# A change to a kernel

A Trainium2 kernel in raw Bass. Each change is traced through the code before it is run; then its result is given, and at the end why.

## The inputs

From the reference program:

~~~python
D_MODEL = 1024
BATCH = 1
SEQ = 256
DEPTH = 2
GRID_W = 64
ROPE_THETA = 10000.0
EPS = 1e-6
Q_BLOCK = 128
MLA_HEADS = 8
MLA_Q_LORA = 256
MLA_KV_LORA = 128
MLA_NOPE = 64
MLA_ROPE = 32
MLA_V = 64
MLA_QK = MLA_NOPE + MLA_ROPE
GQA_HEADS = 8
GQA_KV_HEADS = 2
GQA_HEAD_DIM = 64
POOL_WINDOWS = (2, 4, 8, 16)
POOL_GROUPS = 4
POOL_GROUP = 128
POOL_WIDTH = POOL_GROUPS * POOL_GROUP
N_BRANCH = 3
MLA_OUT = MLA_HEADS * MLA_V
GQA_OUT = GQA_HEADS * GQA_HEAD_DIM
D_FF = 2816
CONV_W = 3
IN_SIZES = (MLA_Q_LORA, MLA_KV_LORA, MLA_ROPE,
            GQA_HEADS * GQA_HEAD_DIM, GQA_KV_HEADS * GQA_HEAD_DIM, GQA_KV_HEADS * GQA_HEAD_DIM,
            POOL_WIDTH, N_BRANCH * D_MODEL)
IN_WIDTH = (MLA_Q_LORA + MLA_KV_LORA + MLA_ROPE
            + (GQA_HEADS + 2 * GQA_KV_HEADS) * GQA_HEAD_DIM
            + POOL_WIDTH + N_BRANCH * D_MODEL)
PLE_DIM = 256
HEAD_DIM = 64
DIFF_HEADS = 4
DSA_HEADS = 8
IDX_HEADS = 8
IDX_DIM = 64
TOPK_MAX = 256
N_GROUPS = 4
D_EXPERT = 256
def setup_inputs(seed=0):
    out = dict(first_inputs(seed))
    for name, value in second_inputs(seed + 1).items():
        if name != "x":
            out[name + "_2"] = value
    return out
def setup_inputs(seed=0):
    import zlib
    import numpy as np
    out = dict(_drawn_inputs(seed))
    spreads = {}
    factors = {'mla_q_norm_g': 2.944,
     'mla_q_head_g': 2.921,
     'mla_k_head_g': 2.713,
     'gqa_q_head_g': 3.018,
     'gqa_k_head_g': 2.96,
     'ffn_conv_b': 2.801,
     'diff_subln_g_2': 8.0,
     'ln1_g_2': 2.866,
     'ln1_b_2': 2.937,
     'b_route_group_2': 8.0,
     'b_route_expert_2': 8.0,
     'ln2_g_2': 3.539,
     'ln2_b_2': 3.038}
    for name, (base, spread) in spreads.items():
        noise = np.random.default_rng([zlib.crc32(name.encode()), seed]).standard_normal(out[name].shape)
        drawn = base * np.exp(spread * noise) if base else spread * noise
        out[name] = __import__('jax').numpy.asarray(drawn.astype(out[name].dtype))
    for name, factor in factors.items():
        out[name] = (out[name] * factor).astype(out[name].dtype)
    return out
~~~

## The kernel

This version passes the check below. Parts that the changes do not touch are left out, as marked.

~~~python
from contextlib import ExitStack
import numpy as np
import concourse.bass as bass
from concourse import mybir
F32 = mybir.dt.float32
F32R = mybir.dt.float32r
I32 = mybir.dt.int32
ACT = mybir.ActivationFunctionType
ALU = mybir.AluOpType
AX_X = mybir.AxisListType.X
P = 128
S = 256
T = S // P
D = 1024
KD = D // P
DEPTH = 2
EPS = 1e-6
LN_EPS = 1e-5
MLA_H, MLA_QL, MLA_KVL, NOPE, ROPE, MLA_V = 8, 256, 128, 64, 32, 64
MLA_QK = NOPE + ROPE
GQA_H, GQA_KV, HD = 8, 2, 64
POOL_WINDOWS = (2, 4, 8, 16)
POOL_G = 4
D_FF = 2816
FF_STEPS = D_FF // S
# ... lines 26 to 33 left out
ROT = HD // 4
# ... lines 35 to 47 left out
def later(value, i, per):
    return value if i is None else i * per + value
# ... lines 50 to 61 left out
        self.eng, self.done, self.n, self.i, self.per = eng, done, 0, None, 0
# ... lines 63 to 66 left out
    def enter(self, i, per):
        self.i, self.per, self.n0 = i, per, self.n
# ... lines 69 to 75 left out
        self.filled_s, self.drained_s, self.use = filled, drained, {}
        for name, lot in order:
            self.use[name] = (lot, count[lot])
            count[lot] += 1
    def claim(self, pe, name, i=None, per=0):
        self.wait_before(pe, name, i, per)
        return self.use[name][0]
    def filled(self, name):
        return self.filled_s[self.use[name][0]]
    def drained(self, name):
        return self.drained_s[self.use[name][0]]
    def wait_filled(self, eng, name, i=None, per=0):
        lot, n = self.use[name]
        eng.wait_ge(self.filled_s[lot], later(n + 1, i, per))
        return lot
    def wait_before(self, eng, name, i=None, per=0):
        lot, n = self.use[name]
        if n:
            eng.wait_ge(self.drained_s[lot], later(n, i, per))
    def wait_drained(self, eng, name, i=None, per=0):
        lot, n = self.use[name]
        eng.wait_ge(self.drained_s[lot], later(n + 1, i, per))
class Stream:
    def __init__(self, K, L, names, widths, ends, loads, turn, free_after, wide_from=None, fourth=None,
                 by_pool=()):
        self.K, self.L, self.names, self.width, self.ends = K, L, names, widths, ends
        self.turn_chunks, self.turn_used, self.turn_lots = turn
        self.free_after, self.fourth = free_after, fourth
        self.at = {n: j for j, n in enumerate(names) if n}
        self.loads = loads
        self.landed, self.ready, self.used, self.before = {}, {}, {}, {}
        self.raw_slot, self.raw_free = {}, {}
        slot, last, ready, used = [0] * (RING + 1), [None] * RING, 0, 0
# ... lines 109 to 136 left out
    def wait_used(self, eng, name, i=None):
        if name in self.ends:
            lot = self.L.use[self.ends[name]][0]
            self.L.wait_filled(eng, self.ends[name], i, self.turn_lots[lot])
        else:
            eng.wait_ge(self.K.sig["chunk_used"], later(self.used[name], i, self.turn_used))
    def may_load(self, sp, name, i=None):
# ... lines 144 to 146 left out
        K, r, n = self.K, self.slot(name), self.columns(name)
# ... lines 148 to 154 left out
    def split_lo(self, dve, name, i=None):
        K, r, n = self.K, self.slot(name), self.columns(name)
        dve.wait_ge(K.sig["hi_ready"], later(self.ready[name], i, self.turn_chunks))
        dve.tensor_tensor(K.lo[:, r, 0:n], self.raw(name)[:, 0:n], K.hi[:, r, 0:n].bitcast(F32),
                          ALU.subtract).then_inc(K.sig["lo_ready"], 1)
    def hi_to(self, act, name, n=0):
        while self.next_hi <= min(self.at[name] + n, len(self.names) - 1):
            if self.names[self.next_hi]:
                self.split_hi(act, self.names[self.next_hi])
            self.next_hi += 1
    def lo_to(self, dve, name, n=0):
        while self.next_lo <= min(self.at[name] + n, len(self.names) - 1):
            chunk = self.names[self.next_lo]
            if chunk and chunk not in self.by_pool:
                self.lo_in_order(dve, chunk, self.names[self.next_lo - 1] in self.by_pool)
            self.next_lo += 1
# ... lines 171 to 178 left out
        K, r = self.K, self.slot(name)
        pe.wait_ge(K.sig["lo_ready"], later(self.ready[name], i, self.turn_chunks))
        return K.hi[:, r, :], K.lo[:, r, :]
    def done(self, last, name):
        if name not in self.ends:
            last.then_inc(self.K.sig["chunk_used"], 1)
# ... lines 185 to 188 left out
class Core:
    def __init__(self, nc, ctx, A):
        self.nc, self.A = nc, A
        self.sig = Signals(nc, ctx)
# ... lines 193 to 198 left out
        self.ident = self.tile("ident", [P, P])
        self.rope = self.tile("rope", [P, T, 96])
        self.stat = self.tile("stat", [P, 256])
        self.floor = self.base
        self.ps = [ctx.enter_context(nc.psum_tensor(f"lot{n}", [P, 2, 512], F32)) for n in range(4)]
        self.landed = [self.sig[f"landed{r}"] for r in range(RING + 1)]
        self.filled = [self.sig[f"filled{n}"] for n in range(6)]
        self.drained = [self.sig[f"drained{n}"] for n in range(6)]
# ... lines 207 to 211 left out
    def over(self, name, shape, offset, dtype=F32):
        return self.nc.alloc_sbuf_tensor_at(name, shape, dtype, offset=offset)
def token_product(K, ST, pe, out, xT, name, start, stop, k0, kn, n, tiles=range(T), c0=0, cn=None, i=None):
    w = [v[:, 0:kn * n].rearrange("p (k c) -> p k c", k=kn) for v in ST.parts(pe, name, i)]
    cn = n if cn is None else cn
    for t in tiles:
        for k in range(kn):
            last = mm3(pe, out(t), [v[:, k0 + k, t * P:(t + 1) * P] for v in xT],
                       [v[:, k, c0:c0 + cn] for v in w], start and k == 0, stop and k == kn - 1)
    return last
def project(K, L, ST, pe, name, chunks, n, xT, kn=4, turned=()):
    lot = L.claim(pe, name)
    for c, chunk in enumerate(chunks):
        for half in turned[c:c + 1] if len(chunks) > 1 else turned:
            L.wait_drained(pe, half)
        last = token_product(K, ST, pe, lambda t: K.ps[lot][:, t, 0:n], xT, chunk, c == 0, c == len(chunks) - 1,
                             c * kn, kn, n)
        ST.done(last, chunk)
    last.then_inc(L.filled(name), 1)
def transpose_x(K, L, pe, src, names, normed=None):
    for half, name in enumerate(names):
        if normed is not None:
            pe.wait_ge(normed, half + 1)
        lot = L.claim(pe, name)
        dst = K.ps[lot][:, :, :].rearrange("p a b -> p (a b)").rearrange("p (k s) -> p k s", k=4)
        for kk in range(4):
            for t in range(T):
                last = pe.transpose(dst[:, kk, t * P:(t + 1) * P],
                                    src[:, t, (4 * half + kk) * P:(4 * half + kk + 1) * P], K.ident[:, :])
        last.then_inc(L.filled(name), 1)
def flat(ap):
    return ap.rearrange("p a b -> p (a b)")
def act_hi(K, L, act, name, dst, src=None):
    lot = L.wait_filled(act, name)
    act.activation(dst, flat(K.ps[lot][:, :, :]) if src is None else src(lot), ACT.Copy)\
       .then_inc(K.sig[f"hi_{name}"], 1)
def dve_lo(K, L, dve, name, dst, hi, src=None):
    lot = L.use[name][0]
    dve.wait_ge(K.sig[f"hi_{name}"], 1)
    dve.tensor_tensor(dst, flat(K.ps[lot][:, :, :]) if src is None else src(lot), hi.bitcast(F32),
                      ALU.subtract).then_inc(L.drained(name), 1)
class Attention:
    def __init__(self, K, L, tag, units, q, k, v, scale, p, pt, mask=None, out=None, norms=None):
        self.K, self.L, self.tag, self.units = K, L, tag, units
        self.norms = norms
        self.q, self.k, self.v, self.scale, self.mask = q, k, v, scale, mask
# ... lines 258 to 260 left out
    def lots(tag, units, then=None, begun=False, out=3):
        order = [] if begun else [(f"{tag}S0", 0), (f"{tag}S1", 1)]
# ... lines 263 to 270 left out
    def scores(self, pe, u):
        lot = self.L.claim(pe, f"{self.tag}S{u}")
# ... lines 273 to 278 left out
        last.then_inc(self.L.filled(f"{self.tag}S{u}"), 1)
    def pe(self, pe, then=None, begun=False):
        K, L, tag = self.K, self.L, self.tag
# ... lines 282 to 284 left out
        for u in range(self.units):
# ... lines 286 to 291 left out
            self.pe_turn(pe, u).then_inc(L.filled(f"{tag}T{u}"), 1)
            L.wait_drained(pe, f"{tag}T{u}")
            L.claim(pe, f"{tag}O{u}")
            self.pe_out(pe, u).then_inc(L.filled(f"{tag}O{u}"), 1)
    def turn_probs(self, pe, u):
        pe.wait_ge(self.K.sig[f"{self.tag}_probs"], u + 1)
        self.L.claim(pe, f"{self.tag}T{u}")
        self.pe_turn(pe, u).then_inc(self.L.filled(f"{self.tag}T{u}"), 1)
    def outputs(self, pe, u):
        self.L.wait_drained(pe, f"{self.tag}T{u}")
        self.L.claim(pe, f"{self.tag}O{u}")
        self.pe_out(pe, u).then_inc(self.L.filled(f"{self.tag}O{u}"), 1)
    def turned(self, act, u, last_out=None):
# ... lines 305 to 308 left out
    def normalise(self, dve, link, u):
        K = self.K
        sums = K.stat[:, 200:208].rearrange("p (b n) -> p b n", b=2)
        inv = K.stat[:, 220:224]
# ... lines 313 to 319 left out
        self.weigh(dve, link, u, inv).then_inc(K.sig[f"{self.tag}_probs"], 1)
# ... lines 321 to 337 left out
    def copy_turned(self, act):
        src, dst = (a.rearrange("p (h c q) -> p h c q", h=2, c=T)
# ... lines 340 to 358 left out
    def weigh(self, dve, link, u, inv):
        p = self.p[:, u % 2, :].rearrange("p (h t k) -> p h t k", h=2, t=T)
        inv = inv.rearrange("p (h t) -> p h t", h=2).unsqueeze(3).to_broadcast([P, 2, T, S])
# ... lines 362 to 364 left out
    def exps(self, act, u, last_turned=None):
        K, L, tag = self.K, self.L, self.tag
        sums = K.stat[:, 200:208].rearrange("p (b n) -> p b n", b=2)
# ... lines 368 to 371 left out
        lot = L.use[f"{tag}S{u}"][0]
        p = self.p[:, u % 2, :].rearrange("p (n k) -> p n k", n=4)
        s = p if self.mask is not None else flat(K.ps[lot][:, :, :]).rearrange("p (n k) -> p n k", n=4)
        for n in range(4):
            k = self.keys[n % T]
            last = act.activation(p[:, n, 0:k], s[:, n, 0:k], ACT.Exp, bias=neg[:, u % 2, n:n + 1],
                                  scale=self.norms(u)[:, n // T, n % T:n % T + 1] if self.norms is not None else
# ... lines 379 to 381 left out
    def act(self, act, then=None, begun=False):
        K, L, tag = self.K, self.L, self.tag
        def turned(u):
# ... lines 385 to 401 left out
    def maxima(self, dve, link, u, last_turned=None):
        K, L, tag = self.K, self.L, self.tag
        neg = K.stat[:, 208:216].rearrange("p (b n) -> p b n", b=2)
        top = K.stat[:, 216:220]
        lot = L.wait_filled(dve, f"{tag}S{u}")
# ... lines 407 to 431 left out
    def dve(self, dve, link, then=None, begun=False):
        K, L, tag = self.K, self.L, self.tag
        sums = K.stat[:, 200:208].rearrange("p (b n) -> p b n", b=2)
        inv = K.stat[:, 220:224]
        def normalise(u):
# ... lines 437 to 443 left out
            self.weigh(dve, link, u, inv).then_inc(K.sig[f"{tag}_probs"], 1)
# ... lines 445 to 456 left out
def ffn_chunks(steps):
    names = ["G0", "U0", None]
    for e in range(1, steps):
        names += [f"G{e}", f"U{e}", f"D{e - 1}"]
    return names + [f"D{steps - 1}"]
def ffn_ends(steps):
    return {f"U{e}": f"H{e}" for e in range(steps)} | {f"D{e}": f"Y{e}t1" for e in range(steps)}
def ffn_lots(steps):
# ... lines 465 to 471 stand in the diff
    with eng.Fori(0, turns) as i:
        if enter:
            enter(i)
        step(1, i)
        step(2, i)
    if leave:
        leave(turns)
# ... lines 479 to 496 left out
def ffn_pe(K, L, ST, pe, steps, xT, h):
    def hidden(e, i=None):
        lot = L.claim(pe, f"H{e}", i, 1)
# ... lines 500 to 506 left out
        last.then_inc(L.filled(f"H{e}"), 1)
    def down(e, i=None):
        pe.wait_ge(K.sig["h_lo"], later(e + 1, i, 2))
        for t in range(T):
# ... lines 511 to 515 left out
                               [v[:, k, n * 512:(n + 1) * 512] for v in w], k == 0, k == T - 1)
            last.then_inc(L.filled(f"Y{e}t{t}"), 1)
    hidden(0)
    def step(e, i):
        hidden(e + 1, i)
# ... lines 521 to 527 stand in the diff
    def step(e, i):
        first(e, i)
        ST.split_hi(act, f"U{e + 1}", i)
        second(e, i)
        ST.split_hi(act, f"D{e}", i)
        high(e, i)
        if e + 2 < steps:
# ... lines 535 to 545 stand in the diff
           .then_inc(K.sig["h_lo"], 1)
    def sums(e, i):
        for t in range(T):
            L.wait_filled(dve, f"Y{e}t{t}", i, 2)
            L.wait_before(dve, f"Y{e}t{t}", i, 2)
            add(e, i, t).then_inc(L.drained(f"Y{e}t{t}"), 1)
    def step(e, i):
        first(e, i)
        ST.split_lo(dve, f"U{e + 1}", i)
        second(e, i)
        if e > 0:
            sums(e - 1, i)
        ST.split_lo(dve, f"D{e}", i)
        low(e, i)
        if e + 2 < steps:
# ... lines 561 to 581 stand in the diff
    stats = K.stat[:, 176:200].rearrange("p (t c n) -> p t c n", t=T, c=2)
    for t in range(T):
        last = dve.bn_stats(stats[:, t, c, :], K.x[:, t, c * 512:(c + 1) * 512])
    link(last)
def moments(K, dve, link):
    stats = K.stat[:, 176:200].rearrange("p (t c n) -> p t c n", t=T, c=2)
    both = K.stat[:, 226:230].rearrange("p (t n) -> p t n", t=T)
    for t in range(T):
        last = dve.bn_aggr(both[:, t, :], stats[:, t, :, :])
    link(last)
    return both[:, :, 0:1], both[:, :, 1:2]
def root_act(K, act, tag):
    act.activation(K.stat[:, 232:233], K.ident[:, 0:1], ACT.Sqrt).then_inc(K.sig["table_in"], 1)
    act.wait_ge(K.sig[f"{tag}_var"], 1)
    act.activation(K.stat[:, 2:4], K.stat[:, 0:2], ACT.Sqrt).then_inc(K.sig[f"{tag}_root"], 1)
def rms_dve(K, dve, link, tag, out, gain):
    mean, var = moments(K, dve, link)
    inv = K.stat[:, 0:T].unsqueeze(2)
    link(dve.tensor_tensor(inv, mean, mean, ALU.mult))
    link(dve.tensor_tensor(inv, inv, var, ALU.add))
    dve.tensor_scalar(inv, inv, EPS, None, ALU.add).then_inc(K.sig[f"{tag}_var"], 1)
    dve.wait_ge(K.sig[f"{tag}_root"], 1)
    link(dve.reciprocal(K.stat[:, 0:T], K.stat[:, 2:4]))
    dve.wait_ge(K.sig[f"{tag}_gain"], 16)
    for h in range(2):
        for t in range(T):
            c = slice(h * 512, (h + 1) * 512)
# ... lines 609 to 614 stand in the diff
    if len(ap.shape) == 3:
        return ap.unsqueeze(3).to_broadcast([P, T, h, d])
    return ap.unsqueeze(1).unsqueeze(1).to_broadcast([P, T, h, d])
def rotate(dve, link, x, half, cos, sin, tmp, h):
    x1, x2 = x[:, :, :, 0:half], x[:, :, :, half:2 * half]
# ... lines 620 to 629 left out
class OneTiles:
    def __init__(self, K):
        K.base = K.floor
        o = {}
        def tile(name, shape, dtype=F32):
            o[name] = K.base
            return K.tile("one_" + name, shape, dtype)
        def over(name, shape, at, dtype=F32, off=0):
            return K.over("one_" + name, shape, o[at] + off, dtype)
# ... lines 639 to 649 stand in the diff
        self.mqT = tile("mqT", [P, MLA_H, S])
        self.mkT = tile("mkT", [P, MLA_H, S])
        self.gqT = tile("gqT", [P, GQA_H // 2, S])
        self.gkT = tile("gkT", [P, GQA_KV, S])
        self.gT_hi = over("gT_hi", [P, 4, S], "gqT", F32R)
# ... lines 655 to 657 left out
        self.tmp = tile("tmp", [P, T, D])
# ... lines 659 to 667 left out
        self.h_hi = over("h_hi", [P, 2, 2, S], "p", F32R)
        self.h_lo = over("h_lo", [P, 2, 2, S], "p", F32R, 4 * KB)
        self.pt = tile("pt", [P, D])
        self.colrows = over("colrows", [P, 2, P], "pt")
        self.conv = over("conv", [P, 2, 2, S], "tmp")
        self.rows = tile("rows", [P, 704])
        self.cols = tile("cols", [P, 2, 92])
def block_one(K, M, layer):
    nc, A, sig, st = K.nc, K.A, K.sig, K.stat
    names = ONE_CHUNKS + ffn_chunks(FF_STEPS)
    order = [("xT0", 0), ("xT1", 1), ("lat", 2), ("gkv", 3), ("gq", 0), ("cT", 1), ("q0", 2), ("q1", 3), ("kv0", 0),
             ("kv1", 1), ("pool", 2), ("cols", 3), ("g4", 0), ("mix", 1), ("g5", 2), ("py", 3), ("g2", 0), ("gqT", 1),
             ("gkT", 2), ("g3", 3), ("gaS0", 0), ("gaS1", 1)]
    order += [(f"g{g}t{t}", 5) for g in (0, 1) for t in range(T)]
    order += [(f"b{b}{c}t{t}", 5) for b in "pg" for c in range(2) for t in range(T)]
# ... lines 683 to 690 stand in the diff
                by_pool=())
    K.h = M.conv[:, 1, :, :]
    hT = (M.hT_hi, M.hT_lo)
    group = GQA_H // GQA_KV
    ga = Attention(K, L, "ga", GQA_H // 2,
# ... lines 696 to 699 left out
                   scale=HD ** -0.5, p=M.p, pt=M.pt, out=(M.gT_hi, M.gT_lo),
                   norms=lambda u: st[:, 16:36].rearrange("p (t h) -> p h t", t=T)[:, 2 * u:2 * u + 2, :])
    ma = Attention(K, L, "ma", MLA_H // 2,
# ... lines 703 to 705 left out
                   scale=MLA_QK ** -0.5, p=M.p, pt=M.pt, out=(M.mT_hi, M.mT_lo),
                   norms=lambda u: st[:, 80:96].rearrange("p (t h) -> p h t", t=T)[:, 2 * u:2 * u + 2, :])
    merged = M.tmp
# ... lines 709 to 742 left out
    with nc.Block() as block:
        @block.sync
        def _(sp):
            sp.dma_start(M.gain[:, :], A["attn_norm_g"][layer].partition_broadcast(P)).then_inc(sig["n1_gain"], 16)
            for name in ONE_CHUNKS:
                ST.may_load(sp, name)
                src = source(name)
                sp.dma_start(ST.raw(name)[:, 0:ST.columns(name)].rearrange("p (k c) -> p k c", k=src.shape[1]),
                             src).then_inc(ST.arrived(name), 16)
                if name == "gkv":
# ... lines 753 to 756 left out
                          .then_inc(sig["rows"], 16)
                        c += n
                    for r0, r1, c, src in ((0, 44, 0, A["ffn_conv_w"][layer][0]), (44, 88, 0, A["ffn_conv_w"][layer][1]),
                                           (88, 92, 0, A["pool_scale"][layer]), (0, 44, 1, A["ffn_conv_w"][layer][2]),
# ... lines 761 to 767 stand in the diff
        def _(pe):
            transpose_x(K, L, pe, M.tmp, ("xT0", "xT1"), sig["n1_normed"])
            project(K, L, ST, pe, "lat", ("lat0", "lat1"), LATENT, hT, turned=("xT0", "xT1"))
            project(K, L, ST, pe, "gkv", ("gkv",), 2 * GQA_KV * HD, hT, kn=KD)
            project(K, L, ST, pe, "gq", ("gq0", "gq1"), 512, hT)
# ... lines 773 to 778 left out
            last.then_inc(L.filled("cT"), 1)
            L.wait_drained(pe, "cT")
            cT = (M.cT_hi, M.cT_lo)
            for name, chunk, n, k0, kn in (("q", "uq", MLA_H * MLA_QK, 0, 2), ("kv", "ukv", MLA_H * 2 * HD, 2, 1)):
                for t in range(T):
                    lot = L.claim(pe, f"{name}{t}")
                    for bank in range(2):
                        c0, cn = bank * 512, min(512, n - bank * 512)
                        last = token_product(K, ST, pe, lambda t: K.ps[lot][:, bank, 0:cn], cT, chunk, True, True,
                                             k0, kn, n, tiles=(t,), c0=c0, cn=cn)
                    last.then_inc(L.filled(f"{name}{t}"), 1)
# ... lines 790 to 793 left out
            pe.transpose(K.ps[lot][:, 1, 0:88], M.colrows[0:88, 1, :], K.ident[0:88, 0:88])\
              .then_inc(L.filled("cols"), 1)
# ... lines 796 to 804 left out
            last.then_inc(L.filled("mix"), 1)
# ... lines 806 to 813 left out
            last.then_inc(L.filled("py"), 1)
            project(K, L, ST, pe, "g2", ("g2a", "g2b"), 512, hT)
            def turn(name, src, pairs):
# ... lines 817 to 821 left out
                last.then_inc(L.filled(name), 1)
            def turn_heads(name, src, half):
# ... lines 824 to 830 left out
                last.then_inc(L.filled(f"{name}{half}"), 1)
            def gate_half(g, t, c):
# ... lines 833 to 837 left out
                if c == 1:
                    last.then_inc(L.filled(f"g{g}t{t}"), 1)
                elif t == 1:
                    ST.done(last, chunk)
            def branch_tile(name, t, xT):
                L.claim(pe, f"{name}t{t}")
                token_product(K, ST, pe, lambda t: K.ps[3][:, 1, :], xT, name, True, True, 0, 4, 512, tiles=(t,))\
                    .then_inc(L.filled(f"{name}t{t}"), 1)
# ... lines 846 to 857 left out
            L.wait_drained(pe, "py")
# ... lines 859 to 881 left out
            branch_tile("bp0", 0, oTp)
            ga.outputs(pe, 3)
            turn_heads("mkT", M.k, 1)
            branch_tile("bp0", 1, oTp)
# ... lines 886 to 889 left out
            branch_tile("bp1", 0, oTp)
            ma.outputs(pe, 0)
            branch_tile("bp1", 1, oTp)
# ... lines 893 to 895 left out
            branch_tile("bg0", 0, gT)
            ma.outputs(pe, 1)
            branch_tile("bg0", 1, gT)
            ma.turn_probs(pe, 2)
            branch_tile("bg1", 0, gT)
            ma.outputs(pe, 2)
            ma.turn_probs(pe, 3)
# ... lines 903 to 920 stand in the diff
            def sigmoid(g):
                lot = L.wait_filled(act, f"g{g}")
                act.activation(M.gates[:, :, g * 512:(g + 1) * 512], K.ps[lot][:, :, :], ACT.Sigmoid)\
                   .then_inc(L.drained(f"g{g}"), 1)
            def root(name, cols):
                act.wait_ge(sig[f"{name}_var"], 1)
                act.activation(st[:, cols], st[:, cols], ACT.Sqrt).then_inc(sig[f"{name}_root"], 1)
            def take(name, dst, part=None, rows=P):
                lot = L.wait_filled(act, name)
                src = flat(K.ps[lot][:, :, :])[0:rows, :] if part is None else part(K.ps[lot])
                act.activation(dst, src, ACT.Copy).then_inc(L.drained(name), 1)
# ... lines 932 to 936 left out
            L.wait_drained(act, "lat")
# ... lines 938 to 966 left out
            L.wait_drained(act, "cols")
            lot = L.wait_filled(act, "py")
            for g in range(POOL_G):
                last = act.activation(M.oTp_hi[:, g, :], flat(K.ps[lot][:, :, :])[:, g * S:(g + 1) * S], ACT.Copy,
                                      scale=M.cols[:, 0, 88 + g:89 + g])
# ... lines 972 to 1005 left out
            for u, after in enumerate(("bg0", "bg1", "bm0", None)):
                if u < 3:
                    ma.exps(act, u + 1, "gaT3" if u == 0 else None)
                ma.turned(act, u, "gaO3" if u == 0 else None)
                if u < 3:
                    ma.act_out(act, u)
                if after:
                    ST.hi_to(act, after)
# ... lines 1014 to 1027 stand in the diff
                    act.wait_ge(sig["h_lo"], later(e, i, 2))
                lot = L.wait_filled(act, f"H{e}", i, 1)
                for b in range(2):
                    for f in range(2):
                        at = 22 * b + f + 2 * true_step(e, i)
                        last = act.activation(M.conv[:, b, f, :], K.ps[lot][:, b, f * S:(f + 1) * S], ACT.Identity,
                                              scale=M.cols[:, 0, bass.ds(44 + at, 1)],
                                              bias=M.cols[:, 1, bass.ds(44 + at, 1)])
                last.then_inc(sig["middle"], 1)
# ... lines 1037 to 1044 stand in the diff
            def take(name, dst, part=None, rows=P):
                lot = L.wait_filled(dve, name)
                src = flat(K.ps[lot][:, :, :])[0:rows, :] if part is None else part(K.ps[lot])
                dve.tensor_copy(dst, src).then_inc(L.drained(name), 1)
            def mul(out, a, b):
                return dve.tensor_tensor(out, a, b, ALU.mult)
# ... lines 1051 to 1109 left out
            lot = L.wait_filled(dve, "cols")
            dve.tensor_copy(M.cols[:, :, 0:88], K.ps[lot][:, :, 0:88])
            dve.tensor_copy(M.cols[:, 0, 88:92], K.ps[lot][:, 0, 88:92]).then_inc(L.drained("cols"), 1)
# ... lines 1113 to 1144 left out
            last.then_inc(L.drained("py"), 1)
# ... lines 1146 to 1151 left out
            def branch_tile(name, b, c, t):
                L.wait_filled(dve, f"{name}{c}t{t}")
                gate = M.gates[:, t, b * D + c * 512:b * D + (c + 1) * 512]
                out = merged[:, t, c * 512:(c + 1) * 512]
                if name == "bp":
                    mul(out, K.ps[3][:, 1, :], gate).then_inc(L.drained(f"{name}{c}t{t}"), 1)
                    return
                mul(gate, K.ps[3][:, 1, :], gate).then_inc(L.drained(f"{name}{c}t{t}"), 1)
# ... lines 1160 to 1200 left out
            ST.lo_to(dve, "bg1")
            branch_tile("bg", 1, 0, 1)
            ma.normalise(dve, link, 3)
            branch_tile("bg", 1, 1, 0)
            ma.dve_out(dve, 2)
            ST.lo_to(dve, "bm0")
# ... lines 1207 to 1235 stand in the diff
                dve.wait_ge(sig["middle"], later(e + 1, i, 2))
                for tap in (0, 2):
                    for b in range(2):
                        for f in range(2):
                            at = 22 * b + f + 2 * true_step(e, i)
                            u, c = K.ps[lot][:, b, f * S:(f + 1) * S], M.conv[:, b, f, :]
                            src, dst = (u[:, 0:S - 1], c[:, 1:S]) if tap == 0 else (u[:, 1:S], c[:, 0:S - 1])
                            w = M.cols[:, tap // 2, bass.ds(at, 1)]
                            last = dve.scalar_tensor_tensor(dst, src, w, dst, ALU.mult, ALU.add)
                    if tap == 0:
                        link(last)
                last.then_inc(L.drained(f"H{e}"), 1)
            def product(e, i):
                dve.wait_ge(sig["silu"], later(e + 1, i, 2))
                dve.tensor_tensor(K.h, M.conv[:, 0, :, :], K.h, ALU.mult).then_inc(sig["h_full"], 1)
# ... lines 1251 to 1258 stand in the diff
TWO_CHUNKS = ["iq0", "iq1", "ik", "dq0", "dq1", "dk0", "dk1", "sq0", "sq1", "sk0", "sk1", "dv0", "dv1", "sv0", "sv1",
              "g0a", "g0b", "g1a", "g1b", "g2a", "g2b", "g3a", "g3b", "bs0", "bs1", "bd0", "bd1",
              "wo00", "wo01", "wo10", "wo11", "route", "pg00", "pg01", "pg10", "pg11", "wple"]
N_ROUTE = N_G + N_E
TWO_WIDTHS = {"ik": KD * (HD + IDX_H), "route": KD * N_ROUTE}
TWO_ENDS = {"ik": "ik", "wo01": "wo0", "wo11": "wo1", "route": "rt", "pg01": "pg0", "pg11": "pg1", "wple": "pl1"}
# ... lines 1265 to 1267 left out
class TwoTiles:
    def __init__(self, K):
        K.base = K.floor
# ... lines 1271 to 1274 left out
        def over(name, shape, at, dtype=F32, off=0):
            return K.over("two_" + name, shape, o[at] + off, dtype)
        KB = 1024
        self.rot = tile("rot", [P, T, ROT])
        self.causal = tile("causal", [P, T, S])
        self.hT_hi = tile("hT_hi", [P, KD, S], F32R)
        self.hT_lo = tile("hT_lo", [P, KD, S], F32R)
# ... lines 1282 to 1286 left out
        self.gates = tile("gates", [P, T, 2 * D])
# ... lines 1288 to 1299 left out
        self.tmp = tile("tmp", [P, T, D])
# ... lines 1301 to 1316 left out
        self.bias = tile("bias", [P, T, S])
        self.act = over("act", [P, 2, D_E], "score")
        self.h_hi = over("h_hi", [P, 2, P], "work", F32R)
        self.h_lo = over("h_lo", [P, 2, P], "work", F32R, KB)
# ... lines 1321 to 1335 left out
        self.over = tile("over", [P, 2], I32)
        self.pos = tile("pos", [P, T], I32)
        self.inv = tile("inv", [P, ROT // 2])
        self.ang = tile("ang", [P, 4, T, ROT // 2])
def rotation_tables(K, M):
    nc, A, sig, st = K.nc, K.A, K.sig, K.stat
# ... lines 1342 to 1346 left out
    with nc.Block() as block:
        @block.sync
        def _(sp):
            with nc.allow_non_contiguous_dma(reason="256 positions, one a partition and tile"):
                sp.dma_start(M.pos[:, :], A["positions_2"][0].rearrange("(t p) -> p t", p=P)).then_inc(sig["tables"], 16)
            sp.dma_start(M.inv[:, :], A["c_inv_freq"][0].partition_broadcast(P)).then_inc(sig["tables"], 16)
# ... lines 1353 to 1378 left out
class DiffAttention(Attention):
    def pe_turn(self, pe, u):
        K, L = self.K, self.L
# ... lines 1382 to 1388 left out
        K = self.K
# ... lines 1390 to 1395 left out
    def copy_turned(self, act):
        src, dst = (a.rearrange("p (h c q) -> p h c q", h=1, c=T) for a in (self.K.ps[2][:, 0, :], self.pt[:, 0:T * S]))
# ... lines 1398 to 1423 left out
def window_lots(tag):
    order = []
# ... lines 1426 to 1432 left out
class Windows:
    def __init__(self, K, M, L, ST, source):
        self.K, self.M, self.L, self.ST, self.source = K, M, L, ST, source
# ... lines 1436 to 1441 left out
        ST = self.ST
# ... lines 1443 to 1446 left out
    def hidden(self, pe, tag, e, bank, i):
        K, M, ST = self.K, self.M, self.ST
# ... lines 1449 to 1453 left out
        if bank:
            last.then_inc(self.L.filled(f"H{e}{tag}"), 1)
# ... lines 1456 to 1461 left out
    def pe(self, pe, tag, i):
        K, M, L, ST = self.K, self.M, self.L, self.ST
        for e in range(E_G):
            more = e + 1 < E_G or tag == "a"
            if more:
                if e + 1 == E_G:
                    pe.wait_ge(K.sig["xw_hi"], later(2, i, 1))
                    pe.wait_ge(K.sig["xw_lo"], later(2, i, 1))
# ... lines 1470 to 1475 left out
            last.then_inc(L.filled(f"T{e}{tag}"), 1)
# ... lines 1477 to 1489 left out
            if tag != "b" and 1 <= e <= T:
                pe.wait_ge(K.sig["back"], later(1 + (tag == "z"), i, 1))
                self.give_back(pe, f"S{e - 1}{tag}", e - 1, i)
        last.then_inc(L.filled(f"Y{tag}"), 1)
    def give_back(self, pe, name, t, i):
        lot = self.L.claim(pe, name, i, WINDOW_TURN[2][self.L.use[name][0]])
# ... lines 1496 to 1498 left out
        last.then_inc(self.L.filled(name), 1)
    def act(self, act, tag, i):
        K, M, L, ST = self.K, self.M, self.L, self.ST
        for e in range(E_G):
# ... lines 1503 to 1507 left out
            act.activation(M.act[:, 0, :], K.ps[lot][:, 0, 0:D_E], ACT.Silu).then_inc(K.sig["silu"], 1)
# ... lines 1509 to 1522 left out
        K, M, L, ST = self.K, self.M, self.L, self.ST
# ... lines 1524 to 1548 left out
    def add(self, dve, name, t, i):
        lot = self.L.wait_filled(dve, name, i, WINDOW_TURN[2][self.L.use[name][0]])
        x = self.K.x[:, t, :]
        dve.tensor_tensor(x, flat(self.K.ps[lot][:, :, :]), x, ALU.add).then_inc(self.L.drained(name), 1)
def norm_dve(K, dve, link, tag, g, b):
    mean, var = moments(K, dve, link)
    inv = K.stat[:, 0:T].unsqueeze(2)
# ... lines 1556 to 1570 left out
    nc, A, sig, st = K.nc, K.A, K.sig, K.stat
    names = TWO_CHUNKS + ["G0a", "U0a"] + window_chunks("a") + window_chunks("z") + \
        ["G0b", "U0b"] + window_chunks("b")
    order = [("xT0", 0), ("xT1", 1), ("iq", 2), ("ik", 3), ("dq", 0), ("dk", 1), ("sq", 2), ("iqT", 3), ("ikT", 0),
             ("sk", 1), ("I0", 2), ("I1", 3), ("I2", 2), ("I3", 3), ("dv", 0), ("sv", 1), ("g0", 2), ("g1", 3),
             ("dqT", 0), ("dkT", 1), ("sqT", 2), ("skT", 3), ("g2", 0), ("g3", 1)]
# ... lines 1577 to 1582 left out
    L = Lots(order, K.filled, K.drained)
    ST = Stream(K, L, names, TWO_WIDTHS, TWO_ENDS | window_ends("a") | window_ends("z") | window_ends("b"),
                {"route": 2}, WINDOW_TURN, {"G1a": ["G0a"], "U1a": ["H0a"], "D0a": ["H0a", "xg2"]}, "G0a", M.fourth,
                by_pool=("bs0", "bs1", "bd0"))
    hT = (M.hT_hi, M.hT_lo)
    merged = M.tmp
# ... lines 1589 to 2134 left out
                dve.tensor_copy(M.weight[:, 0:E_G], K.ps[lot][:, 1, 0:E_G]).then_inc(L.drained("turned"), 1)
# ... lines 2136 to 2182 left out
    inv = (np.float32(10000.0) ** (-np.arange(n, dtype=np.float32) / np.float32(n))).astype(np.float32)
# ... lines 2184 to 2197 left out
    inv = (1.0 / (np.float32(500000.0) ** (np.arange(0, ROT, 2, dtype=np.float32) / np.float32(ROT))))
# ... lines 2199 to 2208 left out
        K = Core(nc, ctx, A)
# ... lines 2210 to 2242 left out
~~~

## The check

Each version is built for the chip and then run in the instruction-level simulator with its race detector on. The run must end, and the outputs must be finite and agree with the reference within bounds. A version can fail by a data race, a semaphore race, a deadlock, NaN or inf, wrong values, a read of memory that it has not written, or a refusal by the build. The simulator fills memory that was never written with NaN and refuses most reads of bytes that still belong to an earlier tile. The race detector takes semaphore waits and drains, with what follows from them, as order. Queue order serves between TensorE's matmuls and transposes, except in the row-tile case below; on another engine it does not order a compute instruction's write after an earlier compute instruction's read, whatever the distance. It also counts as data races, when nothing orders them, two engines on one PSUM bank and 32-partition quadrant, reads included; two matmuls from different row tiles of one tiling mode into one bank and quadrant; and two Pool instructions in which different Q7 cores both read or both write the same 16 partitions, the cores being counted from each operand's start partition. A wait on an engine's compute instruction covers its earlier compute instructions. Most reads of SBUF or PSUM bytes last written under another tensor's name are refused, padding included.

## Change 1, to the kernel above

~~~diff
--- before.py
+++ after.py
@@ -465,7 +465,7 @@
     order = [("H0", 0)]
     for e in range(1, steps):
         order += [(f"H{e}", e % 2), (f"Y{e - 1}t0", 2), (f"Y{e - 1}t1", 3)]
-    return order + [(f"Y{steps - 1}t0", 2), (f"Y{steps - 1}t1", 3)]
+    return order + [(f"Y{steps - 1}t0", steps % 2), (f"Y{steps - 1}t1", (steps - 1) % 2)]
 def ffn_walk(eng, steps, step, enter=None, leave=None):
     turns = (steps - 3) // 2
     step(0, None)
@@ -521,7 +521,7 @@
         down(e, i)
     ffn_walk(pe, steps, step)
     down(steps - 1)
-def ffn_act(K, L, ST, act, steps, first, second, wait_full, h_hi):
+def ffn_act(K, L, ST, act, steps, first, second, wait_full, h_hi, tail):
     def high(e, i):
         wait_full(e, i)
         act.activation(h_hi[:, e % 2, :, :], K.h[:, :, :], ACT.Copy).then_inc(K.sig["h_hi"], 1)
@@ -535,11 +535,10 @@
             ST.split_hi(act, f"G{e + 2}", i)
     ffn_walk(act, steps, step)
     e = steps - 1
-    first(e, None)
-    second(e, None)
     ST.split_hi(act, f"D{e}")
+    tail()
     high(e, None)
-def ffn_dve(K, L, ST, dve, steps, first, second, add, h, enter, leave):
+def ffn_dve(K, L, ST, dve, steps, first, second, add, h, enter, leave, tail):
     def low(e, i):
         dve.wait_ge(K.sig["h_hi"], later(e + 1, i, 2))
         dve.tensor_tensor(h[1][:, e % 2, :, :], K.h[:, :, :], h[0][:, e % 2, :, :].bitcast(F32), ALU.subtract)\
@@ -561,21 +560,26 @@
             ST.split_lo(dve, f"G{e + 2}", i)
     ffn_walk(dve, steps, step, enter, leave)
     e = steps - 1
-    first(e, None)
-    second(e, None)
-    sums(e - 1, None)
-    ST.split_lo(dve, f"D{e}")
-    low(e, None)
-    sums(e, None)
+    tail()
+    for t in range(T):
+        L.wait_filled(dve, f"Y{e - 1}t{t}")
+        L.wait_before(dve, f"Y{e - 1}t{t}")
+        add(e - 1, None, t).then_inc(L.drained(f"Y{e - 1}t{t}"), 1)
+        if t == 0:
+            low(e, None)
+    for t in range(T):
+        L.wait_filled(dve, f"Y{e}t{t}")
+        L.wait_drained(dve, f"Y{e - 1}t{t}")
+        add(e, None, t).then_inc(L.drained(f"Y{e}t{t}"), 1)
     for t in range(T):
         L.wait_drained(dve, f"Y{e}t{t}")
 ONE_CHUNKS = ["lat0", "lat1", "gkv", "gq0", "gq1", "uq", "ukv", "pool0", "pool1", "g4a", "g4b", "window",
               "g5a", "g5b", "pool_w", "g2a", "g2b", "g3a", "g3b", "g0a", "g0b", "g1a", "g1b",
-              "bp0", "bp1", "bg0", "bg1", "bm0", "bm1", "wo00", "wo01", "wo10", "wo11"]
+              "bp0", "bp1", "bg0", "bg1", "bm0", "bm1", "wo00", "wo10", "wo01", "wo11"]
 ONE_WIDTHS = {"lat0": 4 * LATENT, "lat1": 4 * LATENT, "uq": 2 * MLA_H * MLA_QK, "ukv": MLA_H * (NOPE + MLA_V),
               "pool_w": POOL_G * P}
 ONE_ENDS = {"lat1": "lat", "gkv": "gkv", "gq1": "gq", "pool1": "pool", "uq": "q1", "ukv": "kv1", "window": "mix",
-            "pool_w": "py", "wo01": "wo0", "wo11": "wo1"}
+            "pool_w": "py", "wo11": "wot1"}
 ONE_ENDS |= {f"g{g}b": f"g{g}" for g in (4, 5, 2, 3)} | {f"g{g}b": f"g{g}t1" for g in (0, 1)}
 ONE_ENDS |= {f"b{b}{c}": f"b{b}{c}t1" for b in "pg" for c in range(2)} | {f"bm{c}": f"bm{c}" for c in range(2)}
 def half_moments(K, dve, link, c):
@@ -609,6 +613,38 @@
             last = dve.scalar_tensor_tensor(out[:, t, c], K.x[:, t, c], K.stat[:, t:t + 1], gain[:, c],
                                             ALU.mult, ALU.mult)
         last.then_inc(K.sig[f"{tag}_normed"], 1)
+def root_act_of(K, act, tag, t):
+    act.wait_ge(K.sig[f"{tag}_var"], t + 1)
+    act.activation(K.stat[:, 2 + t:3 + t], K.stat[:, t:t + 1], ACT.Sqrt).then_inc(K.sig[f"{tag}_root"], 1)
+def moments_of(K, dve, link, t):
+    both = K.stat[:, 226:230].rearrange("p (t n) -> p t n", t=T)
+    link(dve.bn_aggr(both[:, t, :], K.stat[:, 176:200].rearrange("p (t c n) -> p t c n", t=T, c=2)[:, t, :, :]))
+    return both[:, t, 0:1], both[:, t, 1:2]
+def stats_of(K, dve, t, c):
+    stats = K.stat[:, 176:200].rearrange("p (t c n) -> p t c n", t=T, c=2)
+    return dve.bn_stats(stats[:, t, c, :], K.x[:, t, c * 512:(c + 1) * 512])
+def rms_dve_of(K, dve, link, tag, t, out, gain):
+    mean, var = moments_of(K, dve, link, t)
+    inv = K.stat[:, t:t + 1]
+    link(dve.scalar_tensor_tensor(inv, mean, mean, var, ALU.mult, ALU.add))
+    dve.tensor_scalar(inv, inv, EPS, None, ALU.add).then_inc(K.sig[f"{tag}_var"], 1)
+    dve.wait_ge(K.sig[f"{tag}_root"], t + 1)
+    link(dve.reciprocal(inv, K.stat[:, 2 + t:3 + t]))
+    dve.wait_ge(K.sig[f"{tag}_gain"], 16)
+    for h in range(2):
+        c = slice(h * 512, (h + 1) * 512)
+        dve.scalar_tensor_tensor(out[:, t, c], K.x[:, t, c], inv, gain[:, c], ALU.mult, ALU.mult)\
+           .then_inc(K.sig[f"{tag}_normed"], 1)
+def transpose_tile(K, L, pe, src, name, t, normed):
+    lot = L.claim(pe, name)
+    dst = flat(K.ps[lot][:, :, :])
+    for k in range(KD):
+        if k % 4 == 0:
+            pe.wait_ge(normed, 2 * t + k // 4 + 1)
+        last = pe.transpose(dst[:, k * P:(k + 1) * P], src[:, t, k * P:(k + 1) * P], K.ident[:, :])
+    last.then_inc(L.filled(name), 1)
+def by_feature(K, lot):
+    return flat(K.ps[lot][:, :, :]).rearrange("p (k s) -> p k s", k=KD)
 def heads(ap, h):
     return ap.rearrange("p t (h d) -> p t h d", h=h)
 def over_heads(ap, h, d):
@@ -639,11 +675,11 @@
         KB = 1024
         self.hT_hi = tile("hT_hi", [P, KD, S], F32R)
         self.hT_lo = tile("hT_lo", [P, KD, S], F32R)
-        self.mT_hi = over("mT_hi", [P, 4, S], "hT_lo", F32R)
-        self.mT_lo = over("mT_lo", [P, 4, S], "hT_lo", F32R, 4 * KB)
         self.gates = tile("gates", [P, T, 3 * D])
         self.gain = over("gain", [P, D], "gates")
         self.lat = tile("lat", [P, T, C_POOL])
+        self.mT_hi = over("mT_hi", [P, 4, S], "lat", F32R)
+        self.mT_lo = over("mT_lo", [P, 4, S], "lat", F32R, 4 * KB)
         self.q = tile("q", [P, T, MLA_H * MLA_QK])
         self.kv = tile("kv", [P, T, MLA_H * (NOPE + MLA_V)])
         self.k = tile("k", [P, T, MLA_H * MLA_QK])
@@ -683,8 +719,7 @@
     order += [("gaT0", 2), ("mqT0", 2), ("gaT1", 2), ("mkT0", 2), ("gaT2", 2), ("mqT1", 2), ("gaT3", 2), ("mkT1", 2)]
     order += [("gaS2", 0), ("gaS3", 1), ("maS0", 0), ("maS1", 1)] + [(f"gaO{u}", 4) for u in range(GQA_H // 2)]
     order += Attention.lots("ma", MLA_H // 2, begun=True, out=4)
-    order += [("bm0", 1), ("bm1", 2), ("mT0", 3), ("mT1", 0), ("wo0", 1), ("wo1", 2),
-              ("fT0", 3), ("fT1", 0)]
+    order += [("bm0", 0), ("bm1", 1), ("mT0", 2), ("wot0", 3), ("wot1", 0), ("mT1", 1), ("fTt0", 2), ("fTt1", 1)]
     order += ffn_lots(FF_STEPS)
     L = Lots(order, K.filled, K.drained)
     ST = Stream(K, L, names, ONE_WIDTHS, ONE_ENDS | ffn_ends(FF_STEPS), {}, FFN_TURN, {},
@@ -761,7 +796,7 @@
                                            (44, 88, 1, A["ffn_conv_b"][layer])):
                         sp.dma_start(M.colrows[r0:r1, c, :], src.rearrange("(r p) -> r p", p=P))\
                           .then_inc(sig["colrows"], 16)
-            sp.wait_ge(sig["merged"], 2)
+            sp.wait_ge(sig["merged"], 4)
             sp.dma_start(M.gain[:, :], A["ffn_norm_g"][layer].partition_broadcast(P)).then_inc(sig["n2_gain"], 16)
             ffn_load(K, ST, sp, FF_STEPS, ff_source)
         @block.tensor
@@ -903,18 +938,46 @@
             branch_tile("bg1", 1, gT)
             ma.outputs(pe, 3)
             L.wait_drained(pe, "maO3")
-            for c in range(2):
-                lot = L.claim(pe, f"bm{c}")
-                token_product(K, ST, pe, lambda t: K.ps[lot][:, t, :], (M.mT_hi, M.mT_lo), f"bm{c}", True, True, 0, 4, 512)\
-                    .then_inc(L.filled(f"bm{c}"), 1)
+            def branch_m(c, t):
+                if t == 0:
+                    L.claim(pe, f"bm{c}")
+                token_product(K, ST, pe, lambda t: K.ps[c][:, t, :], (M.mT_hi, M.mT_lo), f"bm{c}", True, True, 0, 4, 512,
+                              tiles=(t,)).then_inc(sig["bm_tile"], 1)
+            def turn_merged(c):
+                lot = L.claim(pe, f"mT{c}")
+                d = flat(K.ps[lot][:, :, :]).rearrange("p (k s) -> p k s", k=4)
+                for t in range(T):
+                    pe.wait_ge(sig["merged"], 2 * c + t + 1)
+                    for k in range(4):
+                        last = pe.transpose(d[:, k, t * P:(t + 1) * P],
+                                            merged[:, t, (4 * c + k) * P:(4 * c + k + 1) * P], K.ident[:, :])
+                last.then_inc(L.filled(f"mT{c}"), 1)
+            def out_part(c, k, t):
+                return token_product(K, ST, pe, lambda t: K.ps[(3, 0)[t]][:, c, :], hT, f"wo{c}{k}", k == 0, k == 1,
+                                     4 * k, 4, 512, tiles=(t,))
+            branch_m(0, 0)
+            branch_m(0, 1)
+            branch_m(1, 0)
+            turn_merged(0)
+            branch_m(1, 1)
             L.wait_drained(pe, "bg1t1")
-            transpose_x(K, L, pe, merged, ("mT0", "mT1"), sig["merged"])
-            for c in range(2):
-                project(K, L, ST, pe, f"wo{c}", (f"wo{c}0", f"wo{c}1"), 512, hT,
-                        turned=("mT0", "mT1") if c == 0 else ())
-            transpose_x(K, L, pe, M.tmp, ("fT0", "fT1"), sig["n2_normed"])
-            for n in ("fT0", "fT1"):
-                L.wait_drained(pe, n)
+            L.claim(pe, "wot0")
+            L.claim(pe, "wot1")
+            L.wait_drained(pe, "mT0")
+            out_part(0, 0, 0)
+            ST.done(out_part(0, 0, 1), "wo00")
+            turn_merged(1)
+            out_part(1, 0, 0)
+            ST.done(out_part(1, 0, 1), "wo10")
+            L.wait_drained(pe, "mT1")
+            out_part(0, 1, 0)
+            out_part(1, 1, 0).then_inc(L.filled("wot0"), 1)
+            ST.done(out_part(0, 1, 1), "wo01")
+            out_part(1, 1, 1).then_inc(L.filled("wot1"), 1)
+            for t in range(T):
+                transpose_tile(K, L, pe, M.tmp, f"fTt{t}", t, sig["n2_normed"])
+            for t in range(T):
+                L.wait_drained(pe, f"fTt{t}")
             ffn_pe(K, L, ST, pe, FF_STEPS, hT, (M.h_hi, M.h_lo))
         @block.scalar
         def _(act):
@@ -1014,14 +1077,18 @@
             act.activation(M.gates[:, :, 0:D], M.gates[:, :, 0:D], ACT.Sigmoid).then_inc(sig["late_gates"], 1)
             ST.hi_to(act, "bm1")
             ma.act_out(act, 3)
-            ST.hi_to(act, "wo01")
+            ST.hi_to(act, "wo00")
             act_hi(K, L, act, "mT0", flat(M.hT_hi[:, 0:4, :]))
+            ST.hi_to(act, "wo10")
             act_hi(K, L, act, "mT1", flat(M.hT_hi[:, 4:8, :]))
             ST.hi_to(act, "wo11")
+            ST.hi_to(act, "G0")
+            act.activation(st[:, 232:233], K.ident[:, 0:1], ACT.Sqrt)
+            root_act_of(K, act, "n2", 0)
             ST.hi_to(act, "U0")
-            root_act(K, act, "n2")
-            act_hi(K, L, act, "fT0", flat(M.hT_hi[:, 0:4, :]))
-            act_hi(K, L, act, "fT1", flat(M.hT_hi[:, 4:8, :]))
+            act_hi(K, L, act, "fTt0", M.hT_hi[:, :, 0:P], lambda lot: by_feature(K, lot))
+            root_act_of(K, act, "n2", 1)
+            act_hi(K, L, act, "fTt1", M.hT_hi[:, :, P:S], lambda lot: by_feature(K, lot))
             ST.hi_to(act, "G1")
             def middle_tap(e, i):
                 if e or i is not None:
@@ -1037,8 +1104,25 @@
             def silu(e, i):
                 L.wait_drained(act, f"H{e}", i, 1)
                 act.activation(M.conv[:, 0, :, :], M.conv[:, 0, :, :], ACT.Silu).then_inc(sig["silu"], 1)
+            def last_step():
+                e = FF_STEPS - 1
+                lot = L.use[f"H{e}"][0]
+                act.wait_ge(sig["h_lo"], e)
+                for b in range(2):
+                    if b == 0:
+                        ST.wait_used(act, f"G{e}")
+                    else:
+                        L.wait_filled(act, f"H{e}")
+                    for f in range(2):
+                        at = 22 * b + f + 2 * e
+                        last = act.activation(M.conv[:, b, f, :], K.ps[lot][:, b, f * S:(f + 1) * S], ACT.Identity,
+                                              scale=M.cols[:, 0, 44 + at:45 + at], bias=M.cols[:, 1, 44 + at:45 + at])
+                    last.then_inc(sig["last_middle"], 1)
+                    if b == 0:
+                        act.wait_ge(sig["last_taps"], 1)
+                        act.activation(M.conv[:, 0, :, :], M.conv[:, 0, :, :], ACT.Silu).then_inc(sig["silu"], 1)
             ffn_act(K, L, ST, act, FF_STEPS, middle_tap, silu,
-                    lambda e, i: act.wait_ge(sig["h_full"], later(e + 1, i, 2)), M.h_hi)
+                    lambda e, i: act.wait_ge(sig["h_full"], later(e + 1, i, 2)), M.h_hi, last_step)
         @block.vector
         def _(dve):
             link = Chain(dve, sig["dve_chain"])
@@ -1207,29 +1291,45 @@
             branch_tile("bg", 1, 1, 1)
             dve.wait_ge(sig["late_gates"], 1)
             ma.dve_out(dve, 3)
-            for c in range(2):
-                ST.lo_to(dve, f"bm{c}", 1)
-                lot = L.wait_filled(dve, f"bm{c}")
-                gate = M.gates[:, :, c * 512:(c + 1) * 512]
-                mul(gate, K.ps[lot][:, :, :], gate).then_inc(L.drained(f"bm{c}"), 1)
-                L.wait_drained(dve, f"bm{c}")
-                dve.tensor_tensor(merged[:, :, c * 512:(c + 1) * 512], merged[:, :, c * 512:(c + 1) * 512], gate, ALU.add)\
-                    .then_inc(sig["merged"], 1)
+            ST.lo_to(dve, "bm1")
+            def merge_m(c, t):
+                dve.wait_ge(sig["bm_tile"], 2 * c + t + 1)
+                gate = M.gates[:, t, c * 512:(c + 1) * 512]
+                out = merged[:, t, c * 512:(c + 1) * 512]
+                ins = mul(gate, K.ps[c][:, t, :], gate)
+                if t == 0:
+                    link(ins)
+                else:
+                    ins.then_inc(L.drained(f"bm{c}"), 1)
+                    L.wait_drained(dve, f"bm{c}")
+                dve.tensor_tensor(out, out, gate, ALU.add).then_inc(sig["merged"], 1)
+            merge_m(0, 0)
+            merge_m(0, 1)
+            ST.lo_to(dve, "wo00")
+            merge_m(1, 0)
             dve_lo(K, L, dve, "mT0", flat(M.hT_lo[:, 0:4, :]), flat(M.hT_hi[:, 0:4, :]))
+            merge_m(1, 1)
+            ST.lo_to(dve, "wo10")
             dve_lo(K, L, dve, "mT1", flat(M.hT_lo[:, 4:8, :]), flat(M.hT_hi[:, 4:8, :]))
             ST.lo_to(dve, "wo11")
-            for c in range(2):
-                lot = L.wait_filled(dve, f"wo{c}")
-                x = K.x[:, :, c * 512:(c + 1) * 512]
-                dve.tensor_tensor(x, x, K.ps[lot][:, :, :], ALU.add).then_inc(L.drained(f"wo{c}"), 1)
-                L.wait_drained(dve, f"wo{c}")
-                half_moments(K, dve, link, c)
-                if c == 0:
-                    ST.lo_to(dve, "G0")
-            rms_dve(K, dve, link, "n2", M.tmp, M.gain)
-            dve_lo(K, L, dve, "fT0", flat(M.hT_lo[:, 0:4, :]), flat(M.hT_hi[:, 0:4, :]))
-            dve_lo(K, L, dve, "fT1", flat(M.hT_lo[:, 4:8, :]), flat(M.hT_hi[:, 4:8, :]))
+            ST.lo_to(dve, "G0")
+            def add_out(t):
+                lot = L.wait_filled(dve, f"wot{t}")
+                dve.tensor_tensor(K.x[:, t, :], K.x[:, t, :], flat(K.ps[lot][:, :, :]), ALU.add)\
+                   .then_inc(L.drained(f"wot{t}"), 1)
+                L.wait_drained(dve, f"wot{t}")
+                stats_of(K, dve, t, 0)
+                link(stats_of(K, dve, t, 1))
+            def low_tile(t):
+                dve_lo(K, L, dve, f"fTt{t}", M.hT_lo[:, :, t * P:(t + 1) * P], M.hT_hi[:, :, t * P:(t + 1) * P],
+                       lambda lot: by_feature(K, lot))
+            add_out(0)
+            rms_dve_of(K, dve, link, "n2", 0, M.tmp, M.gain)
+            add_out(1)
+            low_tile(0)
+            rms_dve_of(K, dve, link, "n2", 1, M.tmp, M.gain)
             ST.lo_to(dve, "U0")
+            low_tile(1)
             ST.lo_to(dve, "G1")
             def outer_taps(e, i):
                 lot = L.use[f"H{e}"][0]
@@ -1251,8 +1351,29 @@
             def add(e, i, t):
                 return dve.tensor_tensor(K.x[:, t, :], K.x[:, t, :],
                                          flat(K.ps[L.use[f"Y{e}t{t}"][0]][:, :, :]), ALU.add)
+            def last_step():
+                e = FF_STEPS - 1
+                lot = L.use[f"H{e}"][0]
+                for b in range(2):
+                    dve.wait_ge(sig["last_middle"], b + 1)
+                    for tap in (0, 2):
+                        for f in range(2):
+                            at = 22 * b + f + 2 * e
+                            u, c = K.ps[lot][:, b, f * S:(f + 1) * S], M.conv[:, b, f, :]
+                            src, dst = (u[:, 0:S - 1], c[:, 1:S]) if tap == 0 else (u[:, 1:S], c[:, 0:S - 1])
+                            last = dve.scalar_tensor_tensor(dst, src, M.cols[:, tap // 2, at:at + 1], dst, ALU.mult, ALU.add)
+                        if tap == 0:
+                            link(last)
+                    if b == 0:
+                        last.then_inc(sig["last_taps"], 1)
+                        ST.split_lo(dve, f"D{e}")
+                    else:
+                        last.then_inc(L.drained(f"H{e}"), 1)
+                L.wait_drained(dve, f"H{e}")
+                dve.wait_ge(sig["silu"], e + 1)
+                dve.tensor_tensor(K.h, M.conv[:, 0, :, :], K.h, ALU.mult).then_inc(sig["h_full"], 1)
             ffn_dve(K, L, ST, dve, FF_STEPS, outer_taps, product, add, (M.h_hi, M.h_lo),
-                    lambda i: link.enter(i, 2), link.leave)
+                    lambda i: link.enter(i, 2), link.leave, last_step)
         @block.gpsimd
         def _(pool):
             ST.lo_by_pool(pool)
~~~

### Trace

1. Hunks in order.
   - `ffn_lots`: the last Y pair moves to lots `steps % 2` and `(steps - 1) % 2`. With `FF_STEPS` = 2816/256 = 11, these are Y10t0 on lot 1 and Y10t1 on lot 0.
   - `ffn_act`, `ffn_dve`: the last step becomes `tail()`, and the last sums interleave with `low`.
   - `ONE_CHUNKS`, `ONE_ENDS`: wo10 now precedes wo01. wo01 loses its end, and wo11 ends at `wot1`.
   - New helpers: per-tile rms, root and transpose.
   - `OneTiles`: `mT_hi` and `mT_lo` move from over hT_lo to over lat, 4 KiB each.
   - `order`: bm0→0, bm1→1, mT0→2, wot0→3, wot1→0, mT1→1, fTt0→2, fTt1→1.
   - SP: waits `merged` ≥ 4 before the gain load.
   - PE: `branch_m`, `turn_merged`, `out_part` and per-tile transposes.
   - ACT: new hi order, per-tile roots, `last_step`.
   - DVE: `merge_m`, `add_out`, `low_tile`, `last_step`.

2. Last Y lots. Y10t0 on lot 1 follows H9, and Y10t1 on lot 0 follows H10. `down` claims the lots in code whose lines are left out. H10 is drained by `last.then_inc(L.drained(f"H{e}"), 1)` in `last_step`, once, after the b = 1 taps. H9 is drained in the ordinary step. The Y9 pair stays on lots 2 and 3. One fill and one drain per name remain, so these counts agree.

3. The split tail. Does Silu on `conv[:, 0]` run before its taps? ACT waits `last_taps` ≥ 1, which DVE increments after tap 2 of b = 0. Tap 2 follows tap 0 through `link(last)`. Does DVE read PSUM bank 0 of lot 0 while PE writes bank 1? Different banks do not collide. ACT gates its bank 0 read on `ST.wait_used(act, f"G{e}")`, and G10 is not in the ends, so this is `chunk_used`. Closed as far as the printed lines go.

4. mT over lat. The two tiles need 8 KiB. The width C_POOL is left out, so the fit is not settled here. The reason for the move can be checked: `dve_lo(... "mT0", flat(M.hT_lo[:, 0:4, :]) ...)` now comes before `merge_m(1, 1)`, while PE may still read mT for `branch_m(1, 1)`. Over hT_lo those accesses would overlap; over lat they do not.

5. Physical ps[3]. wot0 uses lot 3, and bp/bg tiles use `K.ps[3][:, 1, :]` under lot 5. `L.wait_drained(pe, "bg1t1")` stands before `L.claim(pe, "wot0")`, and `L.wait_drained(pe, "maO3")` stands before `branch_m`. Both sub-lots are therefore empty when the matmuls of `out_part` write there.

6. Accumulation in wot0 and wot1. `out_part(c, k, t)` writes bank c of ps[3] for t = 0 or ps[0] for t = 1, with start at k = 0 and stop at k = 1. The open groups are (0,0), (0,1), (1,0) and (1,1) in (c, t), four separate banks. The Trainium skill's PSUM page says a `first_mm` clears the written quadrants of one bank only, so none of these starts harms another open sum.

7. Lot counters of bm0 and bm1. `Lots` gives each name `(lot, count[lot])` and then does `count[lot] += 1`. `wait_filled` asks for `filled_s[lot] >= n + 1`, so every name in `order` must raise its lot's filled semaphore once. The old code did this with `.then_inc(L.filled(f"bm{c}"), 1)`. The new `branch_m` is

   `tiles=(t,)).then_inc(sig["bm_tile"], 1)`

   for both t = 0 and t = 1. Is `L.filled("bm0")` raised elsewhere in the new lines? `merge_m` waits `bm_tile` at 1, 2, 3, 4 and raises `L.drained(f"bm{c}")` at t = 1, and raises `merged`. `turn_merged` raises `L.filled(f"mT{c}")`. The names bm0 and bm1 nevertheless stay in `order` on lots 0 and 1, and in the ends as `f"bm{c}": f"bm{c}"`. No printed line fills them.

8. Numbers for lot 1. Let k be the number of uses of lot 1 before bm1. Then bm1 has n = k, mT1 has n = k + 1, and fTt1 has n = k + 2. Drained is raised for bm1, so `L.claim(pe, "mT1")` waits for drained ≥ k + 1, which `merge_m(1, 1)` supplies. PE turns the merged tiles and raises filled[1] from k to k + 1. ACT's `act_hi(K, L, act, "mT1", ...)` calls `wait_filled`, which demands k + 2. The count stands at k + 1.

9. Can a later fill of lot 1 release ACT? The next is fTt1. PE reaches it only after `L.wait_drained(pe, "mT1")`. That drain is raised by `dve_lo(... "mT1" ...)`, which first waits `hi_mT1`, raised by the very ACT instruction that is waiting. PE waits on DVE, DVE on ACT, and ACT on a PE fill that lies behind PE's own wait. The cycle is closed. The same missing count would affect wot1 on lot 0, where n includes bm0.

10. Does the chunk ring stop earlier? For a chunk in the ends, `wait_used` waits filled of the named lot, so a slot taken over from bm0 would wait for lot 0 to reach a count that PE has not raised. When the loads follow in the ring depends on `may_load`, whose body is left out. Any such stop is also a wait that is never met, of the same kind as step 9.

11. Per-tile norm. The ACT root for t waits `n2_var` ≥ t + 1, and DVE waits `n2_root` ≥ t + 1. `inv` of tile 1 is column 1, separate from column 0. `transpose_tile` waits `n2_normed` at 1, 2, 3, 4, matching four increments from `rms_dve_of`. The lo parts of tile 0 wait `hi_fTt0`. The counts agree, but the run is not expected to get this far.

12. `merge_m` at t = 0 uses `link(ins)` before the add, and at t = 1 it waits drained of bm. Reading ps[0] bank 0 while PE writes bank 1 is a different bank. SP's `merged` ≥ 4 agrees with four increments. No race precedes the stop on these lines.

13. Weighing. The missing fill of bm0 and bm1 does not depend on schedule: on every order, ACT's wait for mT1 asks for one more than PE can have raised, and PE's next fill of that lot lies behind it. The unseen fit of mT in lat is only a possibility. The forecast is that the run stops with ACT, DVE and PE waiting on each other in the first layer of block one.

Verdict before the run: it deadlocks (chance of passing: 4 in 100).

### Result

The version deadlocked.

~~~text
DeadlockException: Deadlock detected!
simulate(): machine quiescent with 54 timeline(s) still parked — deadlock:
  core 0 I-1642: parked on SemWait { wait: SyncWait { sync_type: semaphore, id: 120, ant_name: Some("lo_ready"), wait_mode: sem_ge_imm, wait_value: Some(31), wait_reg: None }, receive_overhead_ns: 29 }
  core 0 I-1660: parked on Device
~~~

## Trying a fix

Steps 7 and 10 name the fault: no fill for bm0 and bm1. lo_ready at 31 is likely wo10's wait, the 31st chunk of ONE_CHUNKS; its hi slot likely waits for bm0's fill. Each second tile must raise filled, and merge_m must wait on it.

~~~diff
--- before.py
+++ after.py
@@ -943,5 +943,5 @@
                     L.claim(pe, f"bm{c}")
                 token_product(K, ST, pe, lambda t: K.ps[c][:, t, :], (M.mT_hi, M.mT_lo), f"bm{c}", True, True, 0, 4, 512,
-                              tiles=(t,)).then_inc(sig["bm_tile"], 1)
+                              tiles=(t,)).then_inc(sig["bm_tile"] if t == 0 else L.filled(f"bm{c}"), 1)
             def turn_merged(c):
                 lot = L.claim(pe, f"mT{c}")
@@ -1294,5 +1294,8 @@
             ST.lo_to(dve, "bm1")
             def merge_m(c, t):
-                dve.wait_ge(sig["bm_tile"], 2 * c + t + 1)
+                if t == 0:
+                    dve.wait_ge(sig["bm_tile"], c + 1)
+                else:
+                    L.wait_filled(dve, f"bm{c}")
                 gate = M.gates[:, t, c * 512:(c + 1) * 512]
                 out = merged[:, t, c * 512:(c + 1) * 512]
~~~

Each of bm0 and bm1 now raises its lot once, after its second tile, so the chunk ring and the waits for mT1 and wot1 get their counts. bm_tile reaches 1 and 2, matching the two first-tile waits. No instruction gains a second increment. The remaining risk is what the deadlock hid: the fit of mT over lat, the left-out lot choice in down, and the split last step. The printed orders there look sound. Chance of passing: 77 in 100.

The patched version passed the check.

The pass confirms that the missing fills caused the deadlock. It does not show which wait stopped first: the hi slot of wo10 was a guess at left-out ring code, marked likely. The patched version was not run on a chip. The patch cures the fault and gives up nothing: the first tile's merge can still overlap the second tile's matmuls. No hunk of the change was tested alone, and no further place shows this slip.

## Why change 1 failed

`Lots` counts one fill for every name in `order` through `self.use[name] = (lot, count[lot])`, and `wait_filled` asks for `later(n + 1, i, per)`. A name that stays listed therefore owes its lot one increment. Before the change, `.then_inc(L.filled(f"bm{c}"), 1)` paid it. A chip would hang too: the counts come from the program, and a count whose next fill lies behind a wait that depends on it is never reached.

The trace in hindsight. Step 7 decided it. Steps 8 and 9 carry the shortage to ACT's wait for mT1, a real stop in the code, but likely not the first one reached: PE uses wo10 before `L.wait_drained(pe, "mT1")`, and ACT and DVE split wo10 before their mT1 work. The chunk ring of step 10, which rests on left-out lines, is the likelier first stop. Step 13's forecast, that ACT, DVE and PE wait on each other, fits that stop as well; only the wait for mT1 that it gives as the ground is likely not the one reached. Step 4 left the fit in lat open; the patched version keeps the move and passes, which settles only that the simulator met no harm from it.

To carry over. When a change replaces the semaphore that an instruction raises, check every counter that still lists the name, here the lot order and the chunk ends, for an increment that no longer comes.
